# A change to a kernel

A Trainium2 kernel in raw Bass. Each change is traced through the code before it is run; then its result is given, and at the end why.

## The inputs

From the reference program:

~~~python
D_MODEL = 1024
BATCH = 1
SEQ = 512
DEPTH = 2
GRID_W = 64
CTX_LEN = 256
N_MIXERS = 4
HEAD_DIM = 64
ROPE_THETA = 10000.0
Q_BLOCK = 128
NORM_EPS = 1e-6
NEG_INF = -1e30
DA_HEADS = D_MODEL // (2 * HEAD_DIM)
DA_V_DIM = 2 * HEAD_DIM
SWA_HEADS = D_MODEL // HEAD_DIM
SWA_KV_HEADS = 4
SWA_WINDOW = 128
GA_HEADS = D_MODEL // HEAD_DIM
GA_KV_HEADS = 4
NA_HEADS = D_MODEL // HEAD_DIM
NA_ROWS = 8
NA_COLS = 16
N_GROUPS = 4
EXPERTS_PER_GROUP = 8
N_EXPERTS = N_GROUPS * EXPERTS_PER_GROUP
TOP_K = 2
D_EXPERT = D_MODEL // 2
MOE_BLOCK = 128
DEPTH_2 = 1
N_MIX_HEADS = D_MODEL // HEAD_DIM
HEADS_PER_MIXER = N_MIX_HEADS // 4
GROUP_WIDTH = HEADS_PER_MIXER * HEAD_DIM
MOBA_BLOCK = 256
MOBA_TOPK = 3
MLA_Q_RANK = D_MODEL // 4
MLA_KV_RANK = D_MODEL // 8
MLA_NOPE = HEAD_DIM
MLA_ROPE = HEAD_DIM // 2
MLA_V = HEAD_DIM
DILATED_BRANCHES = ((128, 1), (512, 4), (2048, 16))
SWA_KV_HEADS_2 = 2
SWA_KV_WIDTH = SWA_KV_HEADS_2 * HEAD_DIM
D_FF = 4 * D_MODEL
EPS = 1e-6
NEG = -1e30
def setup_inputs(seed=0):
    out = dict(first_inputs(seed))
    for name, value in second_inputs(seed + 1).items():
        if name != "x":
            out[name + "_2"] = value
    return out
def setup_inputs(seed=0):
    import zlib
    import numpy as np
    out = dict(_drawn_inputs(seed))
    spreads = {}
    factors = {'norm1_g': 5.55,
     'norm2_g': 3.397,
     'a_subln_g': 3.884,
     'b_sink': 8.0,
     'moe_router_g_b': 4.532,
     'moe_router_e_b': 7.262,
     'attn_norm_g_2': 2.968,
     'moba_q_g_2': 8.0,
     'moba_k_g_2': 8.0,
     'mla_qlat_g_2': 8.0,
     'mla_kvlat_g_2': 6.88,
     'mla_q_g_2': 8.0,
     'mla_k_g_2': 8.0,
     'dil_q_g_2': 8.0,
     'dil_k_g_2': 8.0,
     'swa_q_g_2': 8.0,
     'swa_k_g_2': 8.0,
     'group_out_g_2': 3.757,
     'mlp_norm_g_2': 3.669,
     'swa_sinks_2': 64.0}
    for name, (base, spread) in spreads.items():
        noise = np.random.default_rng([zlib.crc32(name.encode()), seed]).standard_normal(out[name].shape)
        drawn = base * np.exp(spread * noise) if base else spread * noise
        out[name] = jnp.asarray(drawn.astype(out[name].dtype))
    for name, factor in factors.items():
        out[name] = (out[name] * factor).astype(out[name].dtype)
    return out
~~~

## The kernel

This version passes the check below. Parts that the changes do not touch are left out, as marked.

~~~python
import math
from contextlib import ExitStack
import numpy as np
import concourse.bass as bass
from concourse import mybir
F32 = mybir.dt.float32
I32 = mybir.dt.int32
ALU = mybir.AluOpType
ACT = mybir.ActivationFunctionType
AX = mybir.AxisListType
P = 128
D = 1024
KD = D // P
SEQ, CTX = 512, 256
TX, TC = SEQ // P, CTX // P
NT = TX + TC
HD = 64
NH = D // HD
HALVES = (slice(0, HD), slice(HD, P))
NCHUNK = 512
# ... lines 21 to 117 left out
def bcast_rows(vec):
    return vec.partition_broadcast(P)
# ... lines 120 to 138 left out
def enter_layer_0(nc, e, h_t, q_t, k_t, v):
    tiles = list(range(NT))
    items = [(c, t) for c in range(6) for t in tiles]
    kind = lambda c, t: "value" if c >= 4 else "rope" if t >= TC else "plain"
# ... lines 143 to 147 left out
    after = [range(KD + (due[i - 1] if i else 0), KD + due[i]) for i in range(len(items))]
    place = {z: i for i, zs in enumerate(after) for z in zs}
    group_end = {place[KD * g + KD - 1]: g for g in range(1, groups)}
    ring, w_ring, stages = 3, 2, 3
    ahead = 4
    stats = [slice(0, 4), slice(4, NT)]
    with Phase(nc, "qkv0") as ph:
# ... lines 155 to 166 left out
        rope = ph.sb("rope", [P, 2, TX, HD])
# ... lines 168 to 175 left out
        names = ("vec_in g_in ones_in rope_in exp_done act_done step rest_done sq_done summed std_done "
                 "eps_done hat_done hat_turned hat_read slice_used quarter_done quarter_added group_done "
# ... lines 178 to 191 left out
        def _(sp):
# ... lines 193 to 221 left out
            def load_chunk(c):
                if c >= w_ring:
                    sp.wait_ge(s["mm_done"], NT * (c - w_ring + 1))
                for half in range(2):
                    load_half(c, half)
# ... lines 227 to 264 left out
            sp.dma_start(rope[:], e["c_axial"].rearrange("s (t p) d -> p s t d", p=P)).then_inc(
                s["rope_in"], 16)
# ... lines 267 to 271 left out
            todo += [(NT * (c - 1) - 1 if c >= w_ring else -1, 1, load_chunk, c) for c in range(1, 6)]
# ... lines 273 to 405 left out
        def _(dve):
# ... lines 407 to 415 left out
            v_.memset(eps[:], EPS).then_inc(s["eps_done"], 1)
# ... lines 417 to 440 left out
            def sums(part):
                for t in tiles[stats[part]]:
                    dve.wait_ge(s["sq_done"], t + 1)
                    link(v_.tensor_reduce(runs[:, t % 2], sq[:, t % 2].rearrange("p (a b) -> p a b", b=32),
                                          AX.X, ALU.add))
                    v_.tensor_reduce(ss[:, t:t + 1], runs[:, t % 2], AX.X, ALU.add).then_inc(
                        s["summed"], 1)
            def inverse_roots(part):
                dve.wait_ge(s["std_done"], part + 1)
# ... lines 450 to 495 left out
            dve.wait_ge(s["rope_in"], 16)
            j = 0
            for i, (c, t) in enumerate(items):
# ... lines 499 to 502 left out
                else:
# ... lines 504 to 510 left out
                    else:
                        rope_heads(dve, nc, link, dst, src, rope_tmp[:], rope[:, 0, t - TC, :],
                                   rope[:, 1, t - TC, :], 16).then_inc(s["acc_read"], 1)
# ... lines 514 to 518 left out
        def _(act):
            act.wait_ge(s["rest_done"], 1)
            nc.scalar.activation(expn[:], rest[:], ACT.Exp, scale=0.25).then_inc(s["exp_done"], 1)
            act.wait_ge(s["eps_done"], 1)
            def square(t):
                act.wait_ge(x_in[t // 2], 16)
                if t >= 2:
                    act.wait_ge(s["summed"], t - 1)
                nc.scalar.activation(sq[:, t % 2, :], e["res"][:, t, :], ACT.Square).then_inc(
                    s["sq_done"], 1)
            def root(part):
                cols = stats[part]
                act.wait_ge(s["summed"], cols.stop)
                nc.scalar.activation(std[:, cols], ss[:, cols], ACT.Sqrt, scale=1.0 / D,
                                     bias=eps[:]).then_inc(s["std_done"], 1)
# ... lines 534 to 573 left out
def diff_attention(nc, e, q_t, k_t, v, o):
# ... lines 575 to 580 left out
    with Phase(nc, "dif") as ph:
# ... lines 582 to 593 left out
        names = ("zeroed cleared lam_in lam_exp lam_done scored maxed exped combined turned_a turned_b read_a read_b "
# ... lines 595 to 611 left out
        def _(pe):
# ... lines 613 to 630 left out
            def turn_a(g):
                pe.wait_ge(s["combined"], g + 1)
# ... lines 633 to 664 left out
        def _(dve):
# ... lines 666 to 678 left out
            def combine(g):
                width = keys(g) * P
                mix = ratio[:, g % 2:g % 2 + 1]
                dve.wait_ge(s["exped"], 2 * g + 2)
                if g >= 4:
                    dve.wait_ge(s["out_read"], g - 3)
                if g >= 2:
                    dve.wait_ge(s["combined"], g - 1)
                link(nc.vector.reciprocal(inv[:, g % 4, :], total[:, g % 4, :]))
                link(nc.vector.scalar_tensor_tensor(mix, total[:, g % 4, 0:1], lam[:, 3:4],
                                                    inv[:, g % 4, 1:2], ALU.mult, ALU.mult))
                a, b = prob[:, g % 3, 0, 0:width], prob[:, g % 3, 1, 0:width]
                nc.vector.scalar_tensor_tensor(a, b, mix, a, ALU.mult, ALU.add).then_inc(
                    s["combined"], 1)
# ... lines 693 to 695 left out
            for g in range(n):
                combine(g)
# ... lines 698 to 701 left out
        def _(act):
            act.wait_ge(s["lam_done"], 1)
            nc.scalar.activation(lam[:, 0:2], lam[:, 0:2], ACT.Exp).then_inc(s["lam_exp"], 1)
            def exponential(g, m):
                width = keys(g) * P
                if g >= 4:
                    act.wait_ge(s["combined"], g - 3)
# ... lines 709 to 746 left out
def window_attention(nc, e, q_t, k_t, v, o_t):
# ... lines 748 to 766 left out
    with Phase(nc, "swa") as ph:
# ... lines 768 to 777 left out
        names = ("const_in scored masked sunk exped scaled turned read_t weighed out_read step")
# ... lines 779 to 781 left out
        def _(sp):
            sp.dma_start(sinks[:], bcast_rows(e["b_sink"][0])).then_inc(s["const_in"], 16)
            sp.dma_start(masks[:], e["c_band"].rearrange("b p n -> p b n")).then_inc(
                s["const_in"], 16)
            sp.dma_start(e["res"][:, 0, :], bcast_rows(e["final_g"])).then_inc(e["norm2_in"], 16)
            sp.dma_start(e["res"][:, 1, :], bcast_rows(e["attn_norm_g_2"][0])).then_inc(
# ... lines 788 to 840 left out
        def _(dve):
            link = Chain(dve, s["step"])
            v_ = nc.vector
            dve.wait_ge(s["const_in"], 32)
# ... lines 845 to 912 left out
def project_out(nc, e, name, o, tiles, heads, gain, gain_scale, w_dram, gate, norm_gain, shift_scale,
# ... lines 914 to 916 left out
    with Phase(nc, name) as ph:
        w = ph.sb("w", [P, 2, KD, NCHUNK])
        o_t = None if gain is None else ph.sb("o_t", [P, 2, KD, P])
        gates = ph.sb("gates", [P, len(vecs), D]) if vecs else None
# ... lines 921 to 941 left out
        names = ("vec_in g_in sq_done summed std_done eps_done o_done tp_done tp_read mm_done added n_vec_in "
                 "n_sq_done n_summed n_std_done h_done n_tp_done n_tp_read lg_done lg_read step")
# ... lines 944 to 950 left out
        def _(sp):
            if gain is not None:
                sp.dma_start(g[:, 0:gain.shape[0]], bcast_rows(gain)).then_inc(s["g_in"], 16)
# ... lines 954 to 959 left out
            for v in vecs:
                sp.dma_start(gates[:, v, :], bcast_rows(gate(v))).then_inc(s["vec_in"], 16)
            sp.dma_start(n_g[:], bcast_rows(norm_gain)).then_inc(s["n_vec_in"], 16)
            for v in vecs:
                shift, scale = shift_scale(v)
                sp.dma_start(add[:, v, :], bcast_rows(shift)).then_inc(s["n_vec_in"], 16)
                sp.dma_start(mul[:, v, :], bcast_rows(scale)).then_inc(s["n_vec_in"], 16)
            if router:
                for dst, src in [
                        (wr[:, :, 0:NG], e["moe_router_g"][layer].rearrange("(p k) n -> p k n", p=P)),
                        (wr[:, :, NG:], e["moe_router_e"][layer].rearrange("(p k) n -> p k n", p=P)),
                        (bias[:, 0:NG], bcast_rows(e["moe_router_g_b"][layer])),
                        (bias[:, NG:], bcast_rows(e["moe_router_e_b"][layer]))]:
# ... lines 973 to 977 left out
            if store is not None:
                for i, t in enumerate(tiles):
                    sp.wait_ge(s["h_done"], i + 1)
# ... lines 981 to 985 left out
        def _(act):
            def square_slices(i):
                if gain is None or i >= nt:
                    return
                if i >= 1:
                    act.wait_ge(s["summed"], i)
                nc.scalar.activation(sq[:], o[:, i, :], ACT.Square).then_inc(s["sq_done"], 1)
            def root_slices(i):
                if gain is None or i >= nt:
                    return
                act.wait_ge(s["summed"], i + 1)
                nc.scalar.activation(std[:, i, :], ss[:, i, :], ACT.Sqrt, scale=heads / D,
                                     bias=eps[:]).then_inc(s["std_done"], 1)
# ... lines 999 to 1005 left out
            def copy_h(i):
                for half in range(2):
                    act.wait_ge(s["n_tp_done"], 2 * i + half + 1)
# ... lines 1009 to 1024 left out
            act.wait_ge(s["eps_done"], 1)
# ... lines 1026 to 1043 left out
        def _(dve):
            link = Chain(dve, s["step"])
            v = nc.vector
            v.memset(eps[:], EPS).then_inc(s["eps_done"], 1)
            def scale_slices(i):
# ... lines 1049 to 1051 left out
                dve.wait_ge(s["sq_done"], i + 1)
                v.tensor_reduce(ss[:, i, :], sq[:].rearrange("p (h d) -> p h d", h=heads), AX.X,
                                ALU.add).then_inc(s["summed"], 1)
                dve.wait_ge(s["summed"], i + 1)
                rsqrt_mean(v, link, rstd[:, i, :], std[:, i, :], ss[:, i, :], tmp[:, i, :], heads / D,
                           lambda: dve.wait_ge(s["std_done"], i + 1), gain_scale)
# ... lines 1058 to 1066 left out
            def add_products(i):
                for c in range(2):
# ... lines 1069 to 1075 left out
                    link(v.tensor_tensor(part[:], acc[j % 3][:], gates[:, side(tiles[i]), cols],
# ... lines 1077 to 1079 left out
            def normalise_tile(i):
# ... lines 1081 to 1089 left out
                if i >= 2:
                    dve.wait_ge(s["n_tp_done"], 2 * (i - 1))
# ... lines 1092 to 1094 left out
                if not vecs:
                    v.scalar_tensor_tensor(out, e["res"][:, t, :], n_rstd[:, one], n_g[:], ALU.mult,
                                           ALU.mult).then_inc(s["h_done"], 1)
# ... lines 1098 to 1103 left out
                v.tensor_tensor(out, out, add[:, side(t), :].rearrange("p (q k) -> p k q", k=KD),
                                ALU.add).then_inc(s["h_done"], 1)
# ... lines 1106 to 1124 left out
        def _(pe):
# ... lines 1126 to 1150 left out
            def turn_h(i):
                pe.wait_ge(s["h_done"], i + 1)
                for half in range(2):
# ... lines 1154 to 1159 left out
                    tr.then_inc(s["n_tp_done"], 1)
# ... lines 1161 to 1186 left out
        before, iota, rowid, half, rev = (e[x] for x in ("before", "iota", "rowid", "half", "rev"))
# ... lines 1188 to 1281 left out
    ring[name][b] = ring[scope].enter_context(
        nc.sbuf_tensor(f"moe{ring['layer']}_{name}{b}", shape, F32, side="right"))
# ... lines 1284 to 1291 left out
        ring[name] = ring["second"].enter_context(
            nc.sbuf_tensor(f"moe{ring['layer']}_last_{name}", shape, dt, side="right"))
# ... lines 1294 to 1331 left out
def load_chunk(sp, ring, w, widths, c):
    n0 = sum(widths[:c])
    part = w.rearrange("(k p) n -> p k n", p=P)[:, :, n0:n0 + widths[c]]
    sp.dma_start(next_chunks(ring, widths)[c], part).then_inc(ring["next_in"][c], 16)
def enter_1_loads(e, ring, sp):
    (mul, add), (gates, rest) = ([x[:, i] for i in range(2)] for x in next_vectors(ring))
    sp.dma_start(rest[:, 0, :], bcast_rows(e["norm1_g"][1])).then_inc(ring["vec_in"][0], 16)
    for x in range(2):
        shift, scale = norm_vectors(e, 1, 0)(x)
        sp.dma_start(mul[:, x, :], bcast_rows(scale)).then_inc(ring["vec_in"][x], 16)
        sp.dma_start(add[:, x, :], bcast_rows(shift)).then_inc(ring["vec_in"][x], 16)
        if x == 0:
            load_chunk(sp, ring, e["b_w_qkv"][0], [NCHUNK] * 3, 0)
def enter_2_loads(e, ring, sp):
    load_chunk(sp, ring, e["w_in_2"][0], IN2_WIDTHS, 0)
# ... lines 1347 to 1351 left out
def experts(nc, e, layer, tiles, r, ring, head, next_loads):
# ... lines 1353 to 1361 left out
    with Phase(nc, f"moe{layer}") as ph:
# ... lines 1363 to 1394 left out
        ys, gates = tail[:, 0:2, :], tail[:, 2, :]
        part = [gate[0][:], up[0][:]]
        names = ("y_free cleared idx_done turned_x read_x gated upped expd hid_done indexed landed "
                 "turned_h read_h downed y_done step x_step x_tables_done x_slots_done x_read x_ready "
                 "idx_l_done turned_l read_l hits_done y_l_done part_done gates_in ys_in")
# ... lines 1400 to 1410 left out
        def _(sp):
# ... lines 1412 to 1429 left out
            sp.dma_start(gates, bcast_rows(mod_part(e, layer, 5)(0))).then_inc(s["gates_in"], 16)
# ... lines 1431 to 1628 left out
        def _(dve):
# ... lines 1630 to 1753 left out
            dve.wait_ge(s["gates_in"], 16)
# ... lines 1755 to 1763 left out
            link(v.tensor_tensor(ys[:, 0, :], ys[:, 0, :], gates, ALU.mult))
            link(v.tensor_tensor(res, res, ys[:, 0, :], ALU.add))
def mod_part(e, layer, part):
    return lambda v: e["mod_dram"][v, (layer * 6 + part) * D:(layer * 6 + part + 1) * D]
def norm_vectors(e, layer, part):
    return lambda v: (mod_part(e, layer, part)(v), mod_part(e, layer, part + 1)(v))
def routing_tables(nc, stack, scope, layer, nt):
    nb = NE + max_extra(nt)
    new = lambda name, shape, dt=F32, stack=scope: stack.enter_context(
        nc.sbuf_tensor(f"r_{name}{layer}", shape, dt))
    return dict(weight=new("weight", [P, 2, NT], F32, stack), index=new("index", [P, 2, nb + 2], I32),
                expert=new("expert", [1, nb - NE], I32), count=new("count", [1, 1], I32),
                hot=new("hot", [P, 2, nt, NE]), code=new("code", [P, 2, nt]),
                rank=new("rank", [P, 2, nt]), held=new("held", [P, NE]), tg=new("tg", [P, nt, NG]),
                gap=new("gap", [P, nt]))
def layer_0(nc, e, stack):
    tiles = list(range(NT))
    sb = nc.sbuf_tensor
    logits_scope = ExitStack()
    r = routing_tables(nc, stack, logits_scope, 0, NT)
    logits = logits_scope.enter_context(sb("a_logits", [P, NT, NG + NE], F32))
    with sb("a_buffer", [P, NT * D], F32) as buffer:
        h_t = buffer[:].rearrange("p (k n) -> p k n", k=KD)
        o = buffer[:].rearrange("p (t d) -> p t d", t=NT)
        with sb("a_q", [P, 8, NT * P], F32) as q_t, sb("a_k", [P, 8, NT * P], F32) as k_t, \
                sb("a_v", [P, NT, D], F32) as v:
            enter_layer_0(nc, e, h_t, q_t, k_t, v)
            diff_attention(nc, e, q_t, k_t, v, o)
        ring = weight_ring(nc, 0, tiles)
        add_first_slot(nc, ring)
        project_out(nc, e, "out0", o, tiles, 8, e["a_subln_g"][0], 1.0 - LAM_INIT, e["a_w_o"][0],
                    mod_part(e, 0, 2), e["norm2_g"][0], norm_vectors(e, 0, 3), store=e["h_dram"],
                    router=(0, logits), ring=ring)
    add_other_slots(nc, ring)
    with ring["scope"]:
        route(nc, e, 0, tiles, logits, r, ring)
        experts(nc, e, 0, tiles, r, ring, TC, enter_1_loads)
    logits_scope.close()
    return r, ring
def enter_layer_1(nc, e, r, ring, h_t, q_t, k_t, v_t):
    tiles = [*range(TC, NT), *range(TC)]
    items = [(i, c) for i, t in enumerate(tiles) for c in ([0, 1, 2] if t >= TC else [2])]
    first = [next(j for j, it in enumerate(items) if it[0] == i) for i in range(NT)] + [len(items)]
    side = lambda t: 0 if t >= TC else 1
    with Phase(nc, "qkv1") as ph:
        w = next_chunks(ring, [NCHUNK] * 3)
        (mul, add), (gates, rest) = ([x[:, i] for i in range(2)] for x in next_vectors(ring))
        g = rest[:, 0, :]
        rope = ph.sb("rope", [P, 2, TX, HD])
        stage = ph.sb("stage", [P, 3, 8, HD])
        rope_tmp = ph.sb("rope_tmp", [P, 8, HD])
        ys = ph.sb("ys", [P, 2, D])
        h, sq = (ph.sb(x, [P, D]) for x in ("h", "sq"))
        runs, eps = ph.sb("runs", [P, 32]), ph.sb("eps", [P, 1])
        ss, std, rstd, tmp = (ph.sb(x, [P, NT]) for x in ("ss", "std", "rstd", "tmp"))
# ... lines 1819 to 1825 stand in the diff
        @block.gpsimd
        def _(pool):
            scatter_last(nc, e, ring)
        @block.sync
# ... lines 1830 to 1843 stand in the diff
        @block.scalar
        def _(act):
            def square_and_root(i):
                if i >= 1:
                    act.wait_ge(s["combined"], i)
                    act.wait_ge(s["summed"], i)
                nc.scalar.activation(sq[:], e["res"][:, tiles[i], :], ACT.Square).then_inc(
                    s["sq_done"], 1)
                act.wait_ge(s["summed"], i + 1)
                nc.scalar.activation(std[:, i:i + 1], ss[:, i:i + 1], ACT.Sqrt, scale=1.0 / D,
                                     bias=eps[:]).then_inc(s["std_done"], 1)
            def copy_h(i):
                t = tiles[i]
                for half in range(2):
                    act.wait_ge(s["n_tp_done"], 2 * i + half + 1)
                    nc.scalar.copy(h_t[:, 4 * half:4 * half + 4, t * P:(t + 1) * P],
                                   n_tp[half][:]).then_inc(s["n_tp_read"], 1)
            def copy_heads(j):
                i, c = items[j]
                t = tiles[i]
                act.wait_ge(s["tp_done"], j + 1)
                if c == 2:
                    nc.scalar.copy(k_t[:, :, t * P:(t + 1) * P], tp[j % 2][:]).then_inc(
                        s["tp_read"], 1)
                else:
                    cols = slice((t - TC) * P, (t - TC + 1) * P)
                    nc.scalar.activation(q_t[:, 4 * c:4 * c + 4, cols], tp[j % 2][:], ACT.Copy,
                                         scale=-0.125).then_inc(s["tp_read"], 1)
            act.wait_ge(s["eps_done"], 1)
            square_and_root(0)
            copy_h(0)
            for j in range(len(items) + 1):
                i = items[j][0] if j < len(items) else NT
                last = j < len(items) and j == first[i + 1] - 1
                if i + 1 < NT and j == min(first[i] + 1, first[i + 1] - 1):
                    square_and_root(i + 1)
                if last and i + 1 < NT:
                    copy_h(i + 1)
                if j >= 1:
                    copy_heads(j - 1)
        @block.vector
        def _(dve):
            v = nc.vector
            link = Chain(dve, s["step"])
            v.memset(eps[:], EPS).then_inc(s["eps_done"], 1)
            def combine(i):
                t = tiles[i]
                res, a, b = e["res"][:, t, :], ys[:, 0, :], ys[:, 1, :]
                dve.wait_ge(s["y_in"], 16 * i)
                link(v.tensor_scalar(a, a, r["weight"][:, 0, t:t + 1], None, ALU.mult))
                link(v.scalar_tensor_tensor(a, b, r["weight"][:, 1, t:t + 1], a, ALU.mult, ALU.add))
                link(v.tensor_tensor(a, a, gates[:, side(t), :], ALU.mult))
                v.tensor_tensor(res, res, a, ALU.add).then_inc(s["combined"], 1)
            def norm(i):
                t, one = tiles[i], slice(i, i + 1)
                x = side(t)
                if i in (0, TX):
                    dve.wait_ge(ring["vec_in"][x], 16 * (3 - x))
                    link(v.scalar_tensor_tensor(mul[:, x, :], mul[:, x, :], 1.0, g, ALU.add, ALU.mult))
                dve.wait_ge(s["sq_done"], i + 1)
                link(v.tensor_reduce(runs[:], sq[:].rearrange("p (a b) -> p a b", b=32), AX.X,
                                     ALU.add))
                v.tensor_reduce(ss[:, one], runs[:], AX.X, ALU.add).then_inc(s["summed"], 1)
                dve.wait_ge(s["summed"], i + 1)
                rsqrt_mean(v, link, rstd[:, one], std[:, one], ss[:, one], tmp[:, one], 1.0 / D,
                           lambda: dve.wait_ge(s["std_done"], i + 1))
                if i:
                    dve.wait_ge(s["n_tp_done"], 2 * i)
                link(v.scalar_tensor_tensor(h[:], e["res"][:, t, :], rstd[:, one],
                                            mul[:, side(t), :], ALU.mult, ALU.mult))
                v.tensor_tensor(h[:], h[:], add[:, side(t), :], ALU.add).then_inc(s["h_done"], 1)
            def rotate(j):
                i, c = items[j]
                t = tiles[i]
                dve.wait_ge(s["mm_done"], j + 1)
                if j >= 3:
                    dve.wait_ge(s["tp_done"], j - 2)
                dst = stage[:, j % 3, :, :]
                src = acc[j % 3][:].rearrange("p (h d) -> p h d", d=HD)
                if t >= TC:
                    cos, sin = rope[:, 0, t - TC, :], rope[:, 1, t - TC, :]
                if c < 2:
                    rope_heads(dve, nc, link, dst, src, rope_tmp[:], cos, sin, 16).then_inc(
                        s["acc_read"], 1)
                    return
                twice = dst.rearrange("p (g c) d -> p g c d", c=2)
                one, keys = twice[:, :, 0, :], src[:, 0:4, :]
                if t < TC:
                    link(v.tensor_copy(one, keys))
                else:
                    link(rope_heads(dve, nc, link, one, keys, rope_tmp[:, 0:4, :], cos, sin, 16))
# ... lines 1935 to 1948 stand in the diff
        @block.tensor
        def _(pe):
            def turn_h(i):
                pe.wait_ge(s["h_done"], i + 1)
                for half in range(2):
                    if i >= 1:
                        pe.wait_ge(s["n_tp_read"], 2 * i - 1 + half)
                    for q in range(4):
                        k = 4 * half + q
                        tr = nc.tensor.transpose(n_tp[half][:, q, :], h[:, k * P:(k + 1) * P],
                                                 e["ident"][:])
                    tr.then_inc(s["n_tp_done"], 1)
            def turn_heads_of(j):
                pe.wait_ge(s["acc_read"], j + 1)
                if j >= 2:
                    pe.wait_ge(s["tp_read"], j - 1)
                for q in range(4):
                    tr = nc.tensor.transpose(
                        tp[j % 2][:, q, :],
                        stage[:, j % 3, 2 * q:2 * q + 2, :].rearrange("p a d -> p (a d)"),
                        e["ident"][:])
                tr.then_inc(s["tp_done"], 1)
            turn_h(0)
            for j, (i, c) in enumerate(items):
                t = tiles[i]
                if i == 0:
                    pe.wait_ge(ring["next_in"][c], 16)
                if j == first[i]:
                    pe.wait_ge(s["n_tp_read"], 2 * i + 2)
                if j >= 3:
                    pe.wait_ge(s["acc_read"], j - 2)
                for k in range(KD):
                    mm = nc.tensor.matmul(acc[j % 3][:], h_t[:, k, t * P:(t + 1) * P], w[c][:, k, :],
                                          start=(k == 0), stop=(k == KD - 1))
                mm.then_inc(s["mm_done"], 1)
                if j == first[i + 1] - 1 and i + 1 < NT:
                    turn_h(i + 1)
                if j >= 1:
                    turn_heads_of(j - 1)
            turn_heads_of(len(items) - 1)
def layer_1(nc, e, stack, last_r, last_ring):
    stream = list(range(TC, NT))
    sb = nc.sbuf_tensor
    logits_scope = ExitStack()
    r = routing_tables(nc, stack, logits_scope, 1, TX)
    logits = logits_scope.enter_context(sb("b_logits", [P, TX, NG + NE], F32))
    with sb("b_buffer", [P, NT * D], F32) as buffer:
        h_t = buffer[:].rearrange("p (k n) -> p k n", k=KD)
        o = buffer[:, 0:TX * D].rearrange("p (k n) -> p k n", k=KD)
        with sb("b_q", [P, 8, SEQ], F32) as q_t, sb("b_k", [P, 4, NT * P], F32) as k_t, \
                sb("b_v", [P, NT, 4 * HD], F32) as v:
            with last_ring["first"], last_ring["second"]:
                enter_layer_1(nc, e, last_r, last_ring, h_t, q_t, k_t, v)
            e["norm2_in"] = nc.alloc_semaphore("norm2_in")
            window_attention(nc, e, q_t, k_t, v, o)
        ring = weight_ring(nc, 1, stream)
        add_first_slot(nc, ring)
        project_out(nc, e, "out1", o, stream, None, None, 1.0, e["b_w_o"][0], mod_part(e, 1, 2),
# ... lines 2007 to 2014 left out
IN2_WIDTHS = [NCHUNK] * 4 + [QKV2 - 4 * NCHUNK]
# ... lines 2016 to 2020 left out
VALUES2 = (512, 1696, 2336)
QK = 96
def heads_of(ap, width):
    return ap.rearrange("p t (h d) -> p t h d", d=width)
def over(ap, n):
    return ap.unsqueeze(3).broadcast_to([*ap.shape, n])
def gain_over(ap, t, h):
    return ap.unsqueeze(1).unsqueeze(1).broadcast_to([ap.shape[0], t, h, ap.shape[1]])
def enter_block_2(nc, e, r, ring, buffer, hh, mq, mk, mv):
    chunks = [(n0, min(NCHUNK, QKV2 - n0)) for n0 in range(0, QKV2, NCHUNK)]
    n_chunks = len(chunks)
    ys = buffer[:, 0:2 * D].rearrange("p (a d) -> p a d", a=2)
    h, gates = buffer[:, 2 * D:3 * D], buffer[:, 3 * D:4 * D]
    with Phase(nc, "in2") as ph:
        w = next_chunks(ring, IN2_WIDTHS)
        gf, g = e["res"][:, 0, :], e["res"][:, 1, :]
        h_tile = ph.sb("h_tile", [P, KD, P])
        sq = ph.sb("sq", [P, QKV2])
        runs = ph.sb("runs", [P, 32])
        n_ss, n_std, n_rstd, n_tmp = (ph.sb(x, [P, 2, TX]) for x in ("n_ss", "n_std", "n_rstd", "n_tmp"))
        ss, std, rstd, tmp = (ph.sb(x, [P, TX, 24]) for x in ("ss", "std", "rstd", "tmp"))
        gains, lat_g = ph.sb("gains", [P, 6, HD]), ph.sb("lat_g", [P, 384])
        eps = ph.sb("eps", [P, 1])
        w_uq, w_ukv = ph.sb("w_uq", [P, 2, 4 * QK]), ph.sb("w_ukv", [P, 4 * P])
        lat_t = ph.sb("lat_t", [P, 3, P])
        tp = [ph.ps(f"tp{i}", [P, 4, P]) for i in range(2)]
        acc = [ph.ps(f"acc{i}", [P, NCHUNK]) for i in range(3)]
        lat_tp, pq, pkv = ph.ps("lat_tp", [P, 3, P]), ph.ps("pq", [P, 4 * QK]), ph.ps("pkv", [P, 4 * P])
        names = ("gates_in const_in latent_in y_in combined finaled h_done sq_done summed std_done "
                 "eps_done tp_done tp_read mm_done hh_read lat_done lat_tp_done lat_t_done q_done "
                 "kv_done q_read kv_read step")
        s = {x: ph.sem(x) for x in names.split()}
        loaded = ring["next_in"]
        block = ph.block()
        order = [("final", 0), ("norm", 0)]
        for i in range(TX + 1):
            if i >= 1:
                order.append(("heads", i - 1))
            if i + 1 < TX:
                order += [("final", i + 1), ("norm", i + 1)]
        place = {x: n for n, x in enumerate(order)}
        roots = {}
        count = 0
        for x in order:
            count += 3 if x[0] == "heads" else 1
            roots[x] = count
        @block.gpsimd
        def _(pool):
            scatter_last(nc, e, ring)
        @block.sync
        def _(sp):
            src = e["y_dram"].rearrange("(a t p) d -> t p a d", a=2, p=P)
            load_chunk(sp, ring, e["w_in_2"][0], IN2_WIDTHS, 1)
# ... lines 2074 to 2081 stand in the diff
                sp.dma_start(lat_g[:, c0 - 768:c0 - 768 + width],
                             bcast_rows(e["small"][name])).then_inc(s["const_in"], 16)
# ... lines 2084 to 2089 stand in the diff
        @block.scalar
        def _(act):
            def square(kind, i, src):
                n = place[kind, i]
                if n:
                    act.wait_ge(s["summed"], n)
                nc.scalar.activation(sq[:, 0:src.shape[1]], src, ACT.Square).then_inc(s["sq_done"], 1)
            def root(kind, i, dst, src, width):
                act.wait_ge(s["summed"], place[kind, i] + 1)
                nc.scalar.activation(dst, src, ACT.Sqrt, scale=1.0 / width, bias=eps[:]).then_inc(
                    s["std_done"], 1)
            def final(i):
                if i >= 1:
                    act.wait_ge(s["combined"], i)
                square("final", i, e["res"][:, TC + i, :])
                root("final", i, n_std[:, 0, i:i + 1], n_ss[:, 0, i:i + 1], D)
            def norm(i):
                act.wait_ge(s["finaled"], i + 1)
                square("norm", i, e["res"][:, TC + i, :])
                root("norm", i, n_std[:, 1, i:i + 1], n_ss[:, 1, i:i + 1], D)
            def heads(i):
                act.wait_ge(s["hh_read"], n_chunks * (i + 1))
                square("heads", i, hh[:, i, :])
                root("heads", i, std[:, i, 0:22], ss[:, i, 0:22], HD)
                for j, (_, _, width) in enumerate(LATENTS):
                    root("heads", i, std[:, i, 22 + j:23 + j], ss[:, i, 22 + j:23 + j], width)
            def copy_h(i):
                for half in range(2):
                    act.wait_ge(s["tp_done"], 2 * i + half + 1)
                    if i >= 1:
                        act.wait_ge(s["mm_done"], n_chunks * i)
                    nc.scalar.copy(h_tile[:, 4 * half:4 * half + 4, :], tp[half][:]).then_inc(
                        s["tp_read"], 1)
            def copy_hh(i, c):
                n0, width = chunks[c]
                j = i * n_chunks + c
                act.wait_ge(s["mm_done"], j + 1)
                nc.scalar.copy(hh[:, i, n0:n0 + width], acc[j % 3][:, 0:width]).then_inc(s["hh_read"], 1)
            def copy_latents(i):
                act.wait_ge(s["lat_tp_done"], i + 1)
                if i >= 1:
                    act.wait_ge(s["kv_done"], i)
                nc.scalar.copy(lat_t[:], lat_tp[:]).then_inc(s["lat_t_done"], 1)
            def copy_mq(i):
                act.wait_ge(s["q_done"], i + 1)
                nc.scalar.copy(mq[:, i, :, :].rearrange("p h d -> p (h d)"), pq[:]).then_inc(
                    s["q_read"], 1)
            act.wait_ge(s["eps_done"], 1)
            final(0)
            norm(0)
            copy_h(0)
            for i in range(TX + 1):
                if i >= 1:
# ... lines 2143 to 2163 left out
        def _(dve):
            v = nc.vector
            link = Chain(dve, s["step"])
            v.memset(eps[:], EPS).then_inc(s["eps_done"], 1)
            def combine(i):
                res = e["res"][:, TC + i, :]
                a, b = ys[:, 0, :], ys[:, 1, :]
                dve.wait_ge(s["y_in"], 16 * i)
                link(v.tensor_scalar(a, a, r["weight"][:, 0, i:i + 1], None, ALU.mult))
                link(v.scalar_tensor_tensor(a, b, r["weight"][:, 1, i:i + 1], a, ALU.mult, ALU.add))
                link(v.tensor_tensor(a, a, gates, ALU.mult))
                v.tensor_tensor(res, res, a, ALU.add).then_inc(s["combined"], 1)
            def inverse_root(kind, i):
                z, one = (0 if kind == "final" else 1), slice(i, i + 1)
                dve.wait_ge(s["sq_done"], place[kind, i] + 1)
                link(v.tensor_reduce(runs[:], sq[:, 0:D].rearrange("p (a b) -> p a b", b=32), AX.X,
                                     ALU.add))
                v.tensor_reduce(n_ss[:, z, one], runs[:], AX.X, ALU.add).then_inc(s["summed"], 1)
                dve.wait_ge(s["summed"], place[kind, i] + 1)
                rsqrt_mean(v, link, n_rstd[:, z, one], n_std[:, z, one], n_ss[:, z, one],
                           n_tmp[:, z, one], 1.0 / D,
                           lambda: dve.wait_ge(s["std_done"], roots[kind, i]))
            def norms(i):
                res, one = e["res"][:, TC + i, :], slice(i, i + 1)
                inverse_root("final", i)
                v.scalar_tensor_tensor(res, res, n_rstd[:, 0, one], gf, ALU.mult,
                                       ALU.mult).then_inc(s["finaled"], 1)
                inverse_root("norm", i)
                if i >= 1:
                    dve.wait_ge(s["tp_done"], 2 * i)
                v.scalar_tensor_tensor(h, res, n_rstd[:, 1, one], g, ALU.mult,
                                       ALU.mult).then_inc(s["h_done"], 1)
            def heads(i):
                dve.wait_ge(s["sq_done"], place["heads", i] + 1)
                h0 = 0
                for c0, n in RUNS2:
                    link(v.tensor_reduce(ss[:, i, h0:h0 + n],
                                         sq[:, c0:c0 + n * HD].rearrange("p (h d) -> p h d", d=HD),
                                         AX.X, ALU.add))
                    h0 += n
                link(v.tensor_reduce(ss[:, i, 22:23], sq[:, 768:1024], AX.X, ALU.add))
                v.tensor_reduce(ss[:, i, 23:24], sq[:, 1024:1152], AX.X, ALU.add).then_inc(
                    s["summed"], 1)
                dve.wait_ge(s["std_done"], roots["heads", i])
                for j, (_, c0, width) in enumerate(LATENTS):
                    col = slice(22 + j, 23 + j)
                    rsqrt_mean(v, link, rstd[:, i, col], std[:, i, col], ss[:, i, col], tmp[:, i, col],
                               1.0 / width)
                    x = hh[:, i, c0:c0 + width]
                    v.scalar_tensor_tensor(x, x, rstd[:, i, col],
                                           lat_g[:, c0 - 768:c0 - 768 + width], ALU.mult,
                                           ALU.mult).then_inc(s["lat_done"], 1)
                rsqrt_mean(v, link, rstd[:, i, 0:22], std[:, i, 0:22], ss[:, i, 0:22],
                           tmp[:, i, 0:22], 1.0 / HD)
                h0 = 0
                for c0, n in RUNS2:
                    x = hh[:, i, c0:c0 + n * HD].rearrange("p (h d) -> p h d", d=HD)
                    link(v.tensor_tensor(x, x, inner(rstd[:, i, h0:h0 + n], HD), ALU.mult))
                    h0 += n
                for j, (_, c0, n) in enumerate(GAINS2):
                    x = hh[:, i, c0:c0 + n * HD].rearrange("p (h d) -> p h d", d=HD)
                    link(v.tensor_tensor(x, x, middle(gains[:, j, :], n), ALU.mult))
            def keys_and_values(i):
                dve.wait_ge(s["kv_done"], i + 1)
                both = pkv[:].rearrange("p (h d) -> p h d", d=P)
                link(v.tensor_copy(mk[:, i, :, 0:HD], both[:, :, 0:HD]))
                link(v.tensor_copy(mk[:, i, :, HD:QK],
                                   middle(hh[:, i, ROPE_COLS[0]:sum(ROPE_COLS)], 4)))
                v.tensor_copy(mv[:, i, :, :], both[:, :, HD:P]).then_inc(s["kv_read"], 1)
# ... lines 2233 to 2240 stand in the diff
                    combine(i + 1)
                    norms(i + 1)
                if i >= 1:
                    keys_and_values(i - 1)
        @block.tensor
        def _(pe):
            def turn_h(i):
                pe.wait_ge(s["h_done"], i + 1)
                for half in range(2):
                    if i >= 1:
                        pe.wait_ge(s["tp_read"], 2 * i - 1 + half)
                    for q in range(4):
                        k = 4 * half + q
                        tr = nc.tensor.transpose(tp[half][:, q, :], h[:, k * P:(k + 1) * P],
                                                 e["ident"][:])
                    tr.then_inc(s["tp_done"], 1)
            def products(i, c):
                n0, width = chunks[c]
                j = i * n_chunks + c
                if i == 0:
                    pe.wait_ge(loaded[c], 16)
                if c == 0:
                    pe.wait_ge(s["tp_read"], 2 * i + 2)
                if j >= 3:
                    pe.wait_ge(s["hh_read"], j - 2)
                for k in range(KD):
                    mm = nc.tensor.matmul(acc[j % 3][:, 0:width], h_tile[:, k, :],
                                          w[c][:, k, :], start=(k == 0),
                                          stop=(k == KD - 1))
                mm.then_inc(s["mm_done"], 1)
            def turn_latents(i):
                pe.wait_ge(s["lat_done"], 2 * i + 2)
                if i >= 1:
                    pe.wait_ge(s["lat_t_done"], i)
                for k in range(3):
                    tr = nc.tensor.transpose(lat_tp[:, k, :], hh[:, i, 768 + k * P:768 + (k + 1) * P],
                                             e["ident"][:])
                tr.then_inc(s["lat_tp_done"], 1)
            def expand_latents(i):
                pe.wait_ge(s["lat_t_done"], i + 1)
                if i == 0:
                    pe.wait_ge(s["latent_in"], 32)
                else:
                    pe.wait_ge(s["q_read"], i)
                    pe.wait_ge(s["kv_read"], i)
                for k in range(2):
                    mm = nc.tensor.matmul(pq[:], lat_t[:, k, :], w_uq[:, k, :], start=(k == 0),
                                          stop=(k == 1))
                mm.then_inc(s["q_done"], 1)
                nc.tensor.matmul(pkv[:], lat_t[:, 2, :], w_ukv[:], start=True,
                                 stop=True).then_inc(s["kv_done"], 1)
            turn_h(0)
            for i in range(TX + 1):
# ... lines 2294 to 2306 left out
def turn_heads(nc, e, hh, mq, mk, q_t, k_t):
    with Phase(nc, "turn2") as ph:
# ... lines 2309 to 2316 left out
        names = "const_in sq_done summed std_done eps_done ready dk_done tp_done tp_read step"
# ... lines 2318 to 2321 left out
        for which, (a, c, d) in enumerate([(0, 1184, 1952), (256, 1440, None)]):
# ... lines 2323 to 2332 left out
        for which, m in enumerate([mq, mk]):
# ... lines 2334 to 2337 left out
        def _(sp):
            sp.dma_start(gains[:, 0, :], bcast_rows(e["small"]["mla_q_g_2"])).then_inc(s["const_in"], 16)
            sp.dma_start(gains[:, 1, :], bcast_rows(e["small"]["mla_k_g_2"])).then_inc(s["const_in"], 16)
            sp.dma_start(line[:], e["c_line"].rearrange("s (t p) d -> p s t d", p=P)).then_inc(
                s["const_in"], 16)
        @block.scalar
        def _(act):
            for j, m in enumerate([mq, mk]):
                nc.scalar.activation(sq[:, j], m[:], ACT.Square).then_inc(s["sq_done"], 1)
            act.wait_ge(s["eps_done"], 1)
            act.wait_ge(s["summed"], 2)
            nc.scalar.activation(std[:], ss[:], ACT.Sqrt, scale=1.0 / QK, bias=eps[:]).then_inc(
                s["std_done"], 1)
# ... lines 2351 to 2356 left out
        def _(dve):
            v = nc.vector
            link = Chain(dve, s["step"])
            v.memset(eps[:], EPS).then_inc(s["eps_done"], 1)
# ... lines 2361 to 2363 left out
            for j in range(2):
                dve.wait_ge(s["sq_done"], j + 1)
                v.tensor_reduce(ss[:, j], sq[:, j], AX.X, ALU.add).then_inc(s["summed"], 1)
            dve.wait_ge(s["const_in"], 48)
            dve.wait_ge(s["std_done"], 1)
# ... lines 2369 to 2395 left out
def causal_attention(nc, e, q_t, k_t, hh, mv, o):
# ... lines 2397 to 2417 left out
    with Phase(nc, "att2") as ph:
# ... lines 2419 to 2432 left out
        def _(sp):
            sp.dma_start(sinks[:, 0:12], bcast_rows(e["c_neg"])).then_inc(s["sinks_in"], 16)
            sp.dma_start(sinks[:, 12:16], bcast_rows(e["small"]["swa_sinks_2"])).then_inc(
# ... lines 2436 to 2567 left out
        ring, groups = MLP_RING, MLP_GROUPS
# ... lines 2569 to 2675 left out
_INS = ["x", "c", "ctx", "c_ctx", "mod_w", "mod_b", "norm1_g", "norm2_g", "a_w_qkv", "a_w_o",
        "a_lam", "a_subln_g", "b_w_qkv", "b_w_o", "b_sink", "moe_router_g", "moe_router_g_b",
        "moe_router_e", "moe_router_e_b", "moe_w_gate", "moe_w_up", "moe_w_down", "final_g",
        "attn_norm_g_2", "w_in_2", "mla_w_uq_2", "mla_w_ukv_2", "group_out_g_2", "w_o_2",
# ... lines 2680 to 2703 left out
~~~

## The check

Each version is built for the chip and then run in the instruction-level simulator with its race detector on. The run must end, and the outputs must be finite and agree with the reference within bounds. A version can fail by a data race, a semaphore race, a deadlock, NaN or inf, wrong values, a read of memory that it has not written, or a refusal by the build. The simulator fills memory that was never written with NaN and refuses most reads of bytes that still belong to an earlier tile. The race detector takes semaphore waits and drains, with what follows from them, as order. Queue order serves between TensorE's matmuls and transposes, except in the row-tile case below; on another engine it does not order a compute instruction's write after an earlier compute instruction's read, whatever the distance. It also counts as data races, when nothing orders them, two engines on one PSUM bank and 32-partition quadrant, reads included; two matmuls from different row tiles of one tiling mode into one bank and quadrant; and two Pool instructions in which different Q7 cores both read or both write the same 16 partitions, the cores being counted from each operand's start partition. A wait on an engine's compute instruction covers its earlier compute instructions. Most reads of SBUF or PSUM bytes last written under another tensor's name are refused, padding included.

## Change 1, to the kernel above

~~~diff
--- before.py
+++ after.py
@@ -1819,7 +1819,7 @@
         acc = [ph.ps(f"acc{i}", [P, NCHUNK]) for i in range(3)]
         tp = [ph.ps(f"tp{i}", [P, 4, P]) for i in range(2)]
         n_tp = [ph.ps(f"n_tp{i}", [P, 4, P]) for i in range(2)]
-        names = ("gates_in rope_in y_in combined sq_done summed std_done eps_done h_done n_tp_done "
+        names = ("gates_in gates_c_in rope_in y_in combined sq_done summed std_done eps_done h_done n_tp_done "
                  "n_tp_read mm_done acc_read tp_done tp_read step")
         s = {x: ph.sem(x) for x in names.split()}
         block = ph.block()
@@ -1830,14 +1830,13 @@
         def _(sp):
             src = e["y_dram"].rearrange("(a t p) d -> t p a d", a=2, p=P)
             load_chunk(sp, ring, e["b_w_qkv"][0], [NCHUNK] * 3, 1)
+            sp.dma_start(rope[:], e["c_axial"].rearrange("s (t p) d -> p s t d", p=P)).then_inc(
+                s["rope_in"], 16)
             sp.wait_ge(ring["last_out"], 16)
             sp.dma_start(ys[:], src[tiles[1]]).then_inc(s["y_in"], 16)
+            sp.dma_start(gates[:, 0, :], bcast_rows(mod_part(e, 0, 5)(0))).then_inc(s["gates_in"], 16)
             load_chunk(sp, ring, e["b_w_qkv"][0], [NCHUNK] * 3, 2)
-            for x in range(2):
-                sp.dma_start(gates[:, x, :], bcast_rows(mod_part(e, 0, 5)(x))).then_inc(
-                    s["gates_in"], 16)
-            sp.dma_start(rope[:], e["c_axial"].rearrange("s (t p) d -> p s t d", p=P)).then_inc(
-                s["rope_in"], 16)
+            sp.dma_start(gates[:, 1, :], bcast_rows(mod_part(e, 0, 5)(1))).then_inc(s["gates_c_in"], 16)
             for i in range(2, NT):
                 sp.wait_ge(s["combined"], i - 1)
                 sp.dma_start(ys[:], src[tiles[i]]).then_inc(s["y_in"], 16)
@@ -1935,14 +1934,19 @@
                 link(v.tensor_copy(twice[:, :, 1, :], one))
                 v.tensor_copy(v_t[:, t, :], acc[j % 3][:, 4 * HD:8 * HD]).then_inc(s["acc_read"], 1)
             norm(0)
-            dve.wait_ge(s["gates_in"], 32)
-            dve.wait_ge(s["rope_in"], 16)
             for i in range(NT):
                 mine = list(range(first[i], first[i + 1]))
+                if i == 0:
+                    dve.wait_ge(s["gates_in"], 16)
+                    combine(1)
+                    dve.wait_ge(s["rope_in"], 16)
+                if i == 1:
+                    dve.wait_ge(s["gates_c_in"], 16)
                 if len(mine) > 1:
                     rotate(mine[0])
                 if i + 1 < NT:
-                    combine(i + 1)
+                    if i:
+                        combine(i + 1)
                     norm(i + 1)
                 for j in (mine[1:] if len(mine) > 1 else mine):
                     rotate(j)
@@ -2074,8 +2078,7 @@
             sp.wait_ge(ring["last_out"], 16)
             sp.dma_start(ys, src[TC + 1]).then_inc(s["y_in"], 16)
             sp.dma_start(gates, bcast_rows(mod_part(e, 1, 5)(0))).then_inc(s["gates_in"], 16)
-            for c in range(2, n_chunks):
-                load_chunk(sp, ring, e["w_in_2"][0], IN2_WIDTHS, c)
+            load_chunk(sp, ring, e["w_in_2"][0], IN2_WIDTHS, 2)
             for j, (name, _, _) in enumerate(GAINS2):
                 sp.dma_start(gains[:, j, :], bcast_rows(e["small"][name])).then_inc(s["const_in"], 16)
             for name, c0, width in LATENTS:
@@ -2084,6 +2087,8 @@
             sp.dma_start(w_uq[:], e["mla_w_uq_2"][0].rearrange("(k p) n -> p k n", p=P)).then_inc(
                 s["latent_in"], 16)
             sp.dma_start(w_ukv[:], e["mla_w_ukv_2"][0]).then_inc(s["latent_in"], 16)
+            for c in range(3, n_chunks):
+                load_chunk(sp, ring, e["w_in_2"][0], IN2_WIDTHS, c)
             for i in range(2, TX):
                 sp.wait_ge(s["combined"], i - 1)
                 sp.dma_start(ys, src[TC + i]).then_inc(s["y_in"], 16)
@@ -2233,8 +2238,9 @@
             dve.wait_ge(e["norm2_in"], 32)
             norms(0)
             dve.wait_ge(s["gates_in"], 16)
-            dve.wait_ge(s["const_in"], 16 * 8)
             for i in range(TX + 1):
+                if i == 1:
+                    dve.wait_ge(s["const_in"], 16 * 8)
                 if i >= 1:
                     heads(i - 1)
                 if i + 1 < TX:
~~~

### Trace

1. The diff in order.
 - Hunk 1 (qkv1): adds semaphore `gates_c_in` to `names`.
 - Hunk 2 (qkv1, SP): the `rope` load moves ahead of `sp.wait_ge(ring["last_out"], 16)`. The load of `gates[:, 0, :]` moves ahead of chunk 2 and counts on `gates_in`. The load of `gates[:, 1, :]` follows chunk 2 and counts on `gates_c_in`.
 - Hunk 3 (qkv1, DVE): the waits for 32 on `gates_in` and 16 on `rope_in` go. At i == 0 come a wait for 16 on `gates_in`, `combine(1)` and the `rope_in` wait, all before `rotate(mine[0])`. At i == 1 comes a wait on `gates_c_in`. The later `combine(i + 1)` runs only for i >= 1.
 - Hunks 4 and 5 (in2, SP): chunk 2 stays in place; chunks 3 onward go behind gains, latents, `w_uq` and `w_ukv`.
 - Hunk 6 (in2, DVE): the `const_in` wait for 128 moves into the loop at i == 1.

2. Semaphore counts of the gates in qkv1. `gates_in` now gets one DMA's 16, and the wait is 16. `gates_c_in` gets one DMA's 16, and its wait is 16. Each semaphore has a single DMA, so no partial count of another transfer can fill the wait. The Trainium skill's DMA page warns that two DMAs in flight sharing one semaphore can satisfy an intermediate count early; splitting the name avoids exactly that. Had `gates_in` stayed shared, a wait of 16 would have been ambiguous.

3. Does each `combine` read a gate half that has landed? With TC = 2 and NT = 6, `tiles` is [2, 3, 4, 5, 0, 1]. `side` gives 0, 0, 0, 0, 1, 1. `combine(1)` takes tile 3, side 0, after `gates_in` 16. `combine(2)` at i = 1 and `combine(3)` at i = 2 use side 0. `combine(4)` at i = 3 and `combine(5)` at i = 4 use side 1; DVE passed the `gates_c_in` wait at i = 1. Every read is covered. At i = 5 the guard `i + 1 < NT` stops any further combine. At i = 0 the guard `if i:` stops a second `combine(1)`. So tiles 3, 4, 5, 0 and 1 are each combined once, and `combined` ends at 5 as before.

4. The `ys` ring of one slot. The first DMA brings `src[tiles[1]]`, and `combine(1)` waits `y_in` 16. SP trip i = 2 waits `combined` 1, then loads and brings `y_in` to 32; `combine(2)` waits 32. The last SP trip i = 5 waits `combined` 4, and `combine(5)` waits 80. The increment sits on the last operation of `combine`, after linked ones that read `b`, so the overwrite of `ys` is ordered after every read.

5. Does the new place of `combine(1)` race on DVE? The instruction before it is the last of `norm(0)`, writing `h` and reading `add`. `combine(1)` touches `ys`, tile 3 of `e["res"]`, `r["weight"]` and `gates[:, 0]`; none is shared with it. After it, `rotate(0)` touches `acc[0]`, `stage`, `rope_tmp` and `rope`; none is shared with the unlinked final addition, which writes `res` and reads `a`. Next, `norm(1)` reads `res` tile 3 for `h`. It waits `sq_done` 2, and ACT issued that square only after `act.wait_ge(s["combined"], i)` with i = 1. That chain closes the read.

6. `norm(1)` against `norm(0)`, now following `rotate(0)` directly. `runs` is rewritten after `dve.wait_ge(s["summed"], i + 1)` in `norm(0)` covered its last read. `h` is rewritten after `n_tp_done` 2, which PE signals after reading an `h` that `h_done` had released. `sq` is rewritten by ACT only after `summed` 1. These hold wherever `combine(1)` sits.

7. Can the order deadlock? `rotate(0)` now waits behind `y_in` 16 and `gates_in` 16. Both follow `last_out`, raised on the Pool side through `scatter_last`, whose body is left out; the printed block calls it with no wait on this phase. PE: `turn_h(0)` needs `h_done` 1 from `norm(0)`, which precedes the new waits. The three matmul groups j = 0, 1, 2 need chunks and free accumulators. At j = 1 `turn_heads_of(0)` waits `acc_read` 1, from `rotate(0)`. ACT at j = 1 issues `square_and_root(1)` before `copy_heads(0)`; it needs `combined` 1 and `summed` 2, the latter from `norm(1)`, which itself needs `sq_done` 2 already issued. Nothing PE or ACT does is needed by `combine(1)`. No cycle appears. On SP no wait stands between `last_out` and chunk 2 or the second gate, so PE's `next_in[2]` is reached.

8. The rope load now precedes `last_out`. Does it write bytes still being read? `rope` is `ph.sb`, a tensor of this phase, while both ring scopes stay open through `with last_ring["first"], last_ring["second"]`, so the scatter's ring tensors cannot share its bytes. Its source `c_axial` is unrelated to `y_dram`. Whether an earlier scatter from the experts' own buffers may still be in flight at phase entry lies in left-out lines; other tensors here, such as `sq`, are written without any `last_out` wait too, though at other addresses. This stays a small residue. Its reader is `rotate`, first at i = 0, directly behind `dve.wait_ge(s["rope_in"], 16)`.

9. in2 loads. Chunks are 0 from before, then 1, 2, and `range(3, n_chunks)`; `IN2_WIDTHS` has five entries, so 3 and 4 are issued once each. PE's `pe.wait_ge(loaded[c], 16)` guards each chunk by its own semaphore. Chunks 2, 3 and 4 remain after `last_out`, ahead of the first `combined` wait on SP, so no SP wait delays them into a cycle. `w_uq` and `w_ukv` keep `latent_in` 32.

10. in2 `const_in`. It covers `gains` and `lat_g`; six gain rows plus two latents make 128. Which reads happen before i = 1? `norms(0)`, then `combine(1)` and `norms(1)` at i = 0, use `gf`, `g`, `gates` and `ys`, guarded by `norm2_in`, `gates_in` and `y_in`. `gains` and `lat_g` are read only in `heads`, first as `heads(0)` at i = 1, after the moved wait. `keys_and_values` reads `pkv` and `hh`. The same engine keeps the wait valid for later trips.

11. Forecast: no fault was found on any printed path. One more semaphore in a phase that declares sixteen is little growth. The riskiest new access is the `rope` write before `last_out`, closed by its being a phase tensor beside the still-open ring scopes; next is `combine(1)` reading `gates[:, 0, :]`, closed by `dve.wait_ge(s["gates_in"], 16)`. The version should pass.

Verdict before the run: it passes the check (chance of passing: 88 in 100).

### Result

The version passed the check. It also gave the right result on a Trainium2 chip.

## Why change 1 passed

A near version failed with a semaphore race:

~~~text
SemaphoreRace: DVE (I-8801) waits for semaphore $100 qkv1_gates_in >= 16, which can be met by SP (I-8681) (incremented it to 16) and also by SP (I-8683) (incremented it to 32): on hardware the wait may pass after either.
~~~

From that version to this one:

~~~diff
--- before.py
+++ after.py
@@ -1820,5 +1820,5 @@
         tp = [ph.ps(f"tp{i}", [P, 4, P]) for i in range(2)]
         n_tp = [ph.ps(f"n_tp{i}", [P, 4, P]) for i in range(2)]
-        names = ("gates_in rope_in y_in combined sq_done summed std_done eps_done h_done n_tp_done "
+        names = ("gates_in gates_c_in rope_in y_in combined sq_done summed std_done eps_done h_done n_tp_done "
                  "n_tp_read mm_done acc_read tp_done tp_read step")
         s = {x: ph.sem(x) for x in names.split()}
@@ -1837,5 +1837,5 @@
             sp.dma_start(gates[:, 0, :], bcast_rows(mod_part(e, 0, 5)(0))).then_inc(s["gates_in"], 16)
             load_chunk(sp, ring, e["b_w_qkv"][0], [NCHUNK] * 3, 2)
-            sp.dma_start(gates[:, 1, :], bcast_rows(mod_part(e, 0, 5)(1))).then_inc(s["gates_in"], 16)
+            sp.dma_start(gates[:, 1, :], bcast_rows(mod_part(e, 0, 5)(1))).then_inc(s["gates_c_in"], 16)
             for i in range(2, NT):
                 sp.wait_ge(s["combined"], i - 1)
@@ -1942,5 +1942,5 @@
                     dve.wait_ge(s["rope_in"], 16)
                 if i == 1:
-                    dve.wait_ge(s["gates_in"], 32)
+                    dve.wait_ge(s["gates_c_in"], 16)
                 if len(mine) > 1:
                     rotate(mine[0])
~~~

The change could most easily have broken where the single wait for 32 on `gates_in` is split, so that `combine(1)` need not wait for the second gate row. The near version kept both loads on `gates_in`, with waits of 16 and 32. SP issues the second load with no wait on the first, so both can be in flight. The message says that DVE's `qkv1_gates_in >= 16` can be met by SP (I-8681), which took it to 16, and also by SP (I-8683), which took it to 32. In the near version's phase only the loads of `gates[:, 0, :]` and `gates[:, 1, :]` count on `gates_in`, so these are the two.

The line that keeps this version right is the second load, which now ends in `.then_inc(s["gates_c_in"], 16)`, with `dve.wait_ge(s["gates_c_in"], 16)` at i == 1. Each semaphore then has one DMA and one wait. The passing kernel before the change shared `gates_in` safely because it waited only for the total, 32.

The rule comes from the message and from the Trainium skill's DMA page, which says that two DMAs in flight on one semaphore can fill an intermediate count early. With `tiles` as [2, 3, 4, 5, 0, 1], row 1 is first read by `combine(4)`, at i = 3, after the i == 1 wait.

The trace in hindsight. The forecast was right. Step 2 decided it: one DMA per semaphore, and a shared `gates_in` with a wait of 16 named as ambiguous, which is the near version's failure.

Step 11's count of sixteen semaphores holds: the old `names` lists ten on its first line and six on its second.

Steps 7 and 8 rested on left-out lines, the body of `scatter_last` and transfers still in flight at phase entry; the pass settles both for the simulator, and the right result on the chip agrees.

To carry over. When one wait for the total of several DMAs on a semaphore is split so that a reader starts after the first, check that the intermediate count cannot be met by another DMA in flight; a separate semaphore for the later transfer closes it.
